# A change to a kernel

A Trainium2 kernel in raw Bass. Each change is traced through the code before it is run; then its result is given, and at the end why.

## The inputs

From the reference program:

~~~python
D_MODEL = 1024
BATCH = 1
SEQ = 512
DEPTH = 1
GRID_W = 64
CTX_LEN = 256
N_BRANCH = 4
MIX_WIDTH = D_MODEL // N_BRANCH
POOL_WINDOWS = (2, 4, 8, 16)
POOL_GROUPS = len(POOL_WINDOWS)
FNET_GROUPS = 4
HYENA_ORDER = 2
HYENA_BANDS = 16
HYENA_POS_DIM = 1 + 2 * HYENA_BANDS
HYENA_FILTER_HIDDEN = 64
HYENA_DECAY_TARGET = 1e-2
HYENA_FAST_DECAY = 0.3
HYENA_SLOW_DECAY = 1.5
HYENA_DECAY_SHIFT = 0.05
SHORT_CONV = 3
NA_HEAD_DIM = 64
NA_HEADS = MIX_WIDTH // NA_HEAD_DIM
NA_WIN_H = 8
NA_WIN_W = 16
FFN_HIDDEN = 2816
EPS = 1e-6
NEG_INF = -1e30
POOL_OFF = 0
FNET_OFF = POOL_OFF + MIX_WIDTH
HYENA_OFF = FNET_OFF + MIX_WIDTH
NA_OFF = HYENA_OFF + 3 * MIX_WIDTH
GATE_OFF = NA_OFF + 3 * MIX_WIDTH
IN_WIDTH = GATE_OFF + N_BRANCH * D_MODEL
N_MIXERS = 2
N_META = 16
FOX_HEADS = 16
FOX_HEAD_DIM = D_MODEL // FOX_HEADS
FOX_Q_BLOCK = 128
HGRN_EXPAND = 128
HGRN_HEADS = D_MODEL // HGRN_EXPAND
HGRN_DK = HGRN_EXPAND
HGRN_DV = D_MODEL // HGRN_HEADS
HGRN_CHUNK = 64
def setup_inputs(seed=0):
    out = dict(first_inputs(seed))
    for name, value in second_inputs(seed + 1).items():
        if name != "x":
            out[name + "_2"] = value
    return out
def setup_inputs(seed=0):
    import zlib
    import numpy as np
    out = dict(_drawn_inputs(seed))
    spreads = {}
    factors = {'ctx': 3.453,
     'b_mod': 4.329,
     'norm1_g': 8.0,
     'norm2_g': 7.646,
     'pool_scale': 8.0,
     'hyena_conv_b': 8.0,
     'hyena_filt_w1': 5.405,
     'hyena_filt_b1': 8.0,
     'hyena_filt_w2': 5.805,
     'hyena_filt_b2': 8.0,
     'hyena_filt_w3': 5.415,
     'hyena_filt_b3': 8.0,
     'hyena_freq': 8.0,
     'na_rpb': 8.0,
     'ffn_conv_b': 8.0,
     'attn_norm_2': 8.0,
     'ffn_norm_2': 3.906,
     'final_norm_2': 2.888,
     'fox_q_norm_2': 8.0,
     'fox_k_norm_2': 8.0}
    for name, (base, spread) in spreads.items():
        noise = np.random.default_rng([zlib.crc32(name.encode()), seed]).standard_normal(out[name].shape)
        drawn = base * np.exp(spread * noise) if base else spread * noise
        out[name] = jnp.asarray(drawn.astype(out[name].dtype))
    for name, factor in factors.items():
        out[name] = (out[name] * factor).astype(out[name].dtype)
    return out
~~~

## The kernel

This version passes the check below. Parts that the changes do not touch are left out, as marked.

~~~python
import math
import numpy as np
import concourse.bass as bass
from concourse import mybir
from concourse.alu_op_type import AluOpType as ALU
F32 = mybir.dt.float32
F32R = mybir.dt.float32r
ACT = mybir.ActivationFunctionType
AX = mybir.AxisListType
L = 512
NT = 528
D = 1024
EPS = 1e-6
PHASES = []
NPE = [0]
TWO_PI = 2.0 * math.pi
C1 = 6.28125
C2 = 0.0019350051879882812
C3 = TWO_PI - C1 - C2
MAGIC = 12582912.0
VEC = [("b_mod", 48), ("norm1_g", 8), ("norm2_g", 8), ("pool_scale", 2), ("conv_w", 18), ("conv_b", 6),
       ("skip", 4), ("fconv_w", 66), ("fconv_b", 22), ("final_g", 8), ("attn_g", 8), ("ffn_g", 8),
       ("final2_g", 8), ("cc", 16), ("q_g", 1), ("k_g", 1), ("f_b1", 1), ("f_b2", 1), ("f_freq", 1),
       ("fox_b", 1)]
VOFF = {}
NV = 0
# ... lines 27 to 30 left out
    def __init__(self, fn, waits, sem, amount):
        self.fn, self.waits, self.sem, self.amount = fn, waits, sem, amount
        self.used = False
        self.value = 0
class Queue:
    def __init__(self, sem):
        self.sem, self.items, self.last = sem, [], None
    def put(self, fn, after=(), chain=True, sem=None, amount=1):
        waits = [t for t in after if t is not None]
        if chain and self.last is not None:
            waits.append(self.last)
        for t in waits:
            t.used = True
        tok = Tok(fn, waits, sem or self.sem, amount)
        self.items.append(tok)
        self.last = tok
        return tok
    def count(self, totals):
        for t in self.items:
            if t.used or t.amount == 16:
                totals[id(t.sem)] = totals.get(id(t.sem), 0) + t.amount
                t.value = totals[id(t.sem)]
    def emit(self, eng):
        seen = {}
# ... lines 55 to 65 left out
def build(nc, A, out):
    U8 = 1024
    base = (nc.sbuf_base + 31) // 32 * 32
    def sbt(name, shape, dt, off):
        return nc.alloc_sbuf_tensor_at(name, shape, dt, offset=base + off)
    PS = nc.alloc_psum_tensor("PS", [128, 4096], F32)
    def bank(b, n=512, p0=0, p1=128, off=0):
        return PS[p0:p1, b * 512 + off:b * 512 + off + n]
    def sem(name):
        return nc.alloc_semaphore(name)
    PE, V, S, G, SP = (Queue(sem(n)) for n in ("s_pe", "s_dve", "s_act", "s_pool", "s_sp"))
    def mm(o, l, r, start, stop, after=()):
        NPE[0] += 2 if l.dtype == F32 else 1
        return PE.put(lambda e: e.matmul(o, l, r, start=start, stop=stop), after, chain=False)
    def tr(o, i, ident, after=()):
        NPE[0] += 1
        return PE.put(lambda e: e.transpose(o, i, ident), after, chain=False)
    def act(o, i, f, after=(), bias=None, scale=1.0, accum=None):
        kw = {} if bias is None else {"bias": bias}
        if accum is not None:
            kw["accum_out"] = accum
        return S.put(lambda e: e.activation(o, i, f, scale=scale, **kw), after)
    def tt(o, a, b, op, after=(), q=None):
        return (q or V).put(lambda e: e.tensor_tensor(o, a, b, op), after)
    def ts(o, a, s1, s2, op0, op1=None, after=(), q=None):
        if op1 is None:
            return (q or V).put(lambda e: e.tensor_scalar(o, a, s1, None, op0), after)
        return (q or V).put(lambda e: e.tensor_scalar(o, a, s1, s2, op0, op1), after)
    def stt(o, a, s, b, op0, op1, after=()):
        return V.put(lambda e: e.scalar_tensor_tensor(o, a, s, b, op0, op1), after)
    def cp(o, a, after=(), q=None):
        return (q or V).put(lambda e: e.tensor_copy(o, a), after)
    def rcp(o, a, after=()):
        return V.put(lambda e: e.reciprocal(o, a), after)
    def rmax(o, a, after=(), negate=False):
        return V.put(lambda e: e.tensor_reduce(o, a, AX.X, ALU.max, negate=negate), after)
    def memset(q, o, v, after=()):
        return q.put(lambda e: e.memset(o, v), after)
    nload = [0]
    def load(dst, src, after=(), q=None):
        nload[0] += 1
        s = sem(f"ld{nload[0]}")
        return (q or SP).put(lambda e: e.dma_start(dst, src), after, chain=False, sem=s, amount=16)
    VT = sbt("VT", [128, NV], F32, 0)
    ID = sbt("ID", [128, 128], F32, 1024 + 128)
    ONE = sbt("ONE", [128, 128], F32, 1664)
    MASK = sbt("MASK", [128, 128], F32, 2176)
    MODT = sbt("MODT", [128, 96], F32, 2688)
    SM = sbt("SM", [128, 256], F32, 3072)
    CACT = sbt("CACT", [128, 16], F32, 4096)
    CTMP = sbt("CTMP", [128, 16], F32, 4160)
    RST = sbt("RST", [128, 528], F32, 4224)
    FIX = 6400
    assert NV * 4 <= 1152
    WS = sbt("WS", [128, 3, 2048], F32, FIX)
    WH = sbt("WH", [128, 2, 2048], F32R, FIX + 24 * U8)
    WL = sbt("WL", [128, 2, 2048], F32R, FIX + 40 * U8)
    XO = FIX + 56 * U8
    XH = sbt("XH", [128, 8, NT], F32R, XO)
    XL = sbt("XL", [128, 8, NT], F32R, XO + 16896)
    SQ = sbt("SQ", [128, 8, NT], F32, XO + 16896)
    ZO = XO + 33792
    HH = sbt("HH", [128, 22, L], F32R, ZO)
    HL = sbt("HL", [128, 22, L], F32R, ZO + 45056)
    X = sbt("X", [128, 8, L], F32, ZO + 90112)
    TO = ZO + 90112 + 16384
    T = [sbt(f"T{i}", [128, L], F32, TO + 2048 * i) for i in range(3)]
    assert base + TO + 3 * 2048 <= nc.sbuf_usable_end, (base + TO + 6144, nc.sbuf_usable_end)
    def vec(name, i=0, p0=0, p1=128):
        c = VOFF[name] + i
        return VT[p0:p1, c:c + 1]
    A1, AC, A2, AF, QG, MOD1 = 0, 8, 16, 24, 32, 40
    t_vec = load(VT[:, :], A["vecs"])
    t_id = load(ID[:, :], A["ident"])
    t_mask = load(MASK[:, :], A["causal"])
    t_one = memset(G, ONE[:, :], 1.0)
    w_in = A["w_in"].rearrange("(k p) n -> p k n", p=128)
    w_mod = A["w_mod"].rearrange("(k p) n -> p k n", p=128)
    w_br = A["w_branch"].rearrange("(k p) n -> p k n", p=128)
    w_out = A["w_out"].rearrange("(k p) n -> p k n", p=128)
    w_up = A["ffn_w_up"].rearrange("(k p) n -> p k n", p=128)
    w_dn = A["ffn_w_down"].rearrange("(k p) n -> p k n", p=128)
    f_in = A["fox_w_in"].rearrange("(k p) n -> p k n", p=128)
    f_out = A["fox_w_out"].rearrange("(k p) n -> p k n", p=128)
    u_in = A["ffn_w_in"].rearrange("(k p) n -> p k n", p=128)
    u_out = A["ffn_w_out"].rearrange("(k p) n -> p k n", p=128)
    chunks = []
    def cols(w, c, n, raw=False, k0=0, k1=8):
        chunks.append((raw, k1 - k0, n, [(0, w[:, k0:k1, c:c + n])]))
    for i in range(8):
        cols(w_mod, 256 * i, 256, raw=True)
    for i in range(8):
        cols(w_in, 256 * i, 256)
    for dd in range(4):
        for b in range(4):
            cols(w_in, 2048 + b * 1024 + dd * 256, 256)
            cols(w_mod, 256 * (8 + 4 * dd + b), 256, raw=True)
        cols(w_br, dd * 256, 256)
    for i in range(4):
        cols(w_out, 256 * i, 256)
    for f in range(22):
        chunks.append((False, 8, 256, [(0, w_up[:, :, 128 * f:128 * f + 128]),
                                       (128, w_up[:, :, 2816 + 128 * f:2816 + 128 * f + 128])]))
    for m in range(8):
        for h in range(2):
            cols(w_dn, 128 * m, 128, k0=11 * h, k1=11 * h + 11)
    for i in range(16):
        cols(f_in, 256 * i, 256)
    cols(f_in, 4096, 16)
    for i in range(4):
        cols(f_out, 256 * i, 256)
    for f in range(22):
        chunks.append((False, 8, 256, [(0, u_in[:, :, 128 * f:128 * f + 128]),
                                       (128, u_in[:, :, 2816 + 128 * f:2816 + 128 * f + 128])]))
    for m in range(8):
        for h in range(2):
            cols(u_out, 128 * m, 128, k0=11 * h, k1=11 * h + 11)
    s_ws = [[sem(f"s_ws{i}_{j}") for j in range(2)] for i in range(3)]
    class Stream:
        def __init__(self):
            self.at = -1
            self.loaded = 0
            self.split = 0
            self.landed = {}
            self.left = {}
            self.conv = {}
            self.nconv = 0
            self.done = {}
            self.place = {}
        def loads(self):
            while self.loaded < len(chunks):
                j = self.loaded
                if j >= 3 and j - 3 not in self.left:
                    return
                raw, nk, n, parts = chunks[j]
                after = self.left[j - 3] if j >= 3 else []
                view = WS[:, j % 3, 0:nk * n].rearrange("p (k n) -> p k n", k=nk)
                toks = []
                for x, (c, src) in enumerate(parts):
                    w = src.shape[2]
                    dst = view[:, :, c:c + w]
                    toks.append(SP.put(lambda e, dst=dst, src=src: e.dma_start(dst, src), after, chain=False,
                                       sem=s_ws[j % 3][x], amount=16))
                self.landed[j] = toks
                self.loaded += 1
        def convert(self, j):
            raw, nk, n, parts = chunks[j]
            if raw or j in self.conv:
                return
            q = self.nconv
            self.place[j] = q % 2
            old = self.done.get(q - 2)
            size = nk * n
            src = WS[:, j % 3, 0:size]
            h = act(WH[:, q % 2, 0:size], src, ACT.Copy, after=[*self.landed[j], old])
            lo = tt(WL[:, q % 2, 0:size], src, WH[:, q % 2, 0:size].bitcast(F32), ALU.subtract, after=[h, old])
            self.conv[j] = (h, lo, q)
            self.left[j] = [h, lo]
            self.nconv += 1
        def next(self):
            if self.at >= 0:
                if self.at in self.conv:
                    self.done[self.conv[self.at][2]] = PE.last
                elif self.at not in self.left:
                    self.left[self.at] = [PE.last]
            self.at += 1
            j = self.at
            self.loads()
            self.convert(j)
            if j + 1 < len(chunks):
                if j + 1 in self.landed:
                    self.convert(j + 1)
            self.loads()
            raw, nk, n, parts = chunks[j]
            if raw:
                v = WS[:, j % 3, 0:nk * n].rearrange("p (k n) -> p k n", k=nk)
                return v, None, self.landed[j]
            s = self.place[j]
            vh = WH[:, s, 0:nk * n].rearrange("p (k n) -> p k n", k=nk)
            vl = WL[:, s, 0:nk * n].rearrange("p (k n) -> p k n", k=nk)
            return vh, vl, [self.conv[j][0], self.conv[j][1]]
    W = Stream()
    free = {b: [] for b in range(8)}
    t_rst = [None]
    ring = [0]
    def take(b):
        r = free[b]
        free[b] = []
        return r
    def nextbank(banks=(0, 1, 2)):
        ring[0] += 1
        return banks[ring[0] % len(banks)]
    def prod(o, terms, after=(), first=True, last=True):
        n = len(terms)
        for i, (lh, ll, rh, rl) in enumerate(terms):
            t = mm(o, lh, rh, first and i == 0, False, after if i == 0 else ())
            t = mm(o, lh, rl, False, False)
            t = mm(o, ll, rh, False, last and i == n - 1)
        return t
    def prod32(o, terms, after=()):
        n = len(terms)
        for i, (l, r) in enumerate(terms):
            t = mm(o, l, r, i == 0, i == n - 1, after if i == 0 else ())
        return t
    def split(hi, lo, full, after=()):
        h = act(hi, full, ACT.Copy, after=after)
        l = tt(lo, full, hi.bitcast(F32), ALU.subtract, after=[h, *after])
        return [h, l]
    def rms_stats(sq, after, src, n, c0, stat, ready=()):
        blocks = [(x, min(128, n - x)) for x in range(0, n, 128)]
        nb, w = len(blocks), blocks[0][1]
        fr = [t for i in range(nb) for t in take(3 + i)]
        for k in range(8):
            s = act(sq[:, k, c0:c0 + n], src(k), ACT.Square, after=[*after[k], *(ready if k == 0 else ())])
            for i, (x, w) in enumerate(blocks):
                t = mm(bank(3 + i, 1, p1=w), sq[:, k, c0 + x:c0 + x + w], ONE[:, 0:1], k == 0, k == 7,
                       [s, t_one, *fr] if i == 0 else ())
        sums = PS[0:w, 1536:1536 + 512 * nb].rearrange("p (i c) -> p i c", c=512)[:, :, 0]
        s = act(stat[0:w, 0:nb], sums, ACT.Sqrt, after=[t, t_eps], bias=SM[0:w, 255:256], scale=1.0 / D)
        for i in range(nb):
            free[3 + i] = [s]
        r = rcp(stat[0:w, 0:nb], stat[0:w, 0:nb], after=[s])
        b = 3
        fr = take(b)
        for i, (x, w) in enumerate(blocks):
            v = ts(RST[0:w, x:x + w], ID[0:w, 0:w], stat[0:w, i:i + 1], None, ALU.mult, after=[t_id, t_rst[0]])
            t = mm(bank(b, w, off=x), ONE[0:w, :], RST[0:w, x:x + w], True, True, [v, *fr])
        t_rst[0] = t
        return b, t
    def rms_apply(st, src, n, c0, scales, shifts, dst, sq, ready=(), full=False):
        b, t = st
        toks = []
        late = None
        for k in range(8):
            cell = dst(k) if full else sq[:, k, c0:c0 + n]
            v = stt(cell, src(k), scales(k), bank(b, n), ALU.mult, ALU.mult, after=[t, *ready])
            if full:
                toks.append([v])
                continue
            hi, lo = dst(k)
            if shifts is None:
                h = act(hi, cell, ACT.Copy, after=[v, *ready])
                now = lambda hi=hi, lo=lo, h=h, cell=cell: toks.append(
                    [h, tt(lo, cell, hi.bitcast(F32), ALU.subtract, after=[h])])
            else:
                h = act(hi, cell, ACT.Identity, after=[v, *ready], bias=shifts(k))
                now = lambda hi=hi, lo=lo, h=h, cell=cell, k=k: toks.append(
                    [h, stt(lo, cell, shifts(k), hi.bitcast(F32), ALU.add, ALU.subtract, after=[h])])
            if late:
                late()
            late = now
        free[b] = [v]
        if late:
            late()
        return toks
    def prodk(outs, terms_of, after, ready_k):
        for k in range(8):
            for x, o in enumerate(outs):
                lh, ll, rh, rl = terms_of[x][k]
                w = [*after, *ready_k[k]] if x == 0 else ()
                mm(o, lh, rh, k == 0, False, w)
                mm(o, lh, rl, False, False)
                t = mm(o, ll, rh, False, k == 7)
        return t
    t_eps = memset(G, SM[:, 255:256], EPS)
    def mark(name):
        PHASES.append((name, NPE[0]))
    cc0 = VOFF["cc"]
    s = act(CACT[:, :], VT[:, cc0:cc0 + 16], ACT.Silu, after=[t_vec])
    t_cact = s
    CA = CACT[:, :].rearrange("p (j k) -> p j k", j=2)
    MT = MODT[:, :].rearrange("p (m j) -> p m j", j=2)
    MODB = 7
    t_mod = {}
    def modchunk(i):
        w, _, ready = W.next()
        fr = take(MODB)
        for m in range(2):
            for k in range(8):
                t = mm(bank(MODB, 2, off=2 * (2 * i + m)), w[:, k, 128 * m:128 * m + 128], CA[:, :, k],
                       k == 0, k == 7, [*ready, t_cact, *fr] if k == 0 else ())
        for m in range(2):
            mb = 2 * i + m
            v = ts(MODT[:, 2 * mb:2 * mb + 2], bank(MODB, 2, off=2 * mb), vec("b_mod", mb), None, ALU.add,
                   after=[t, t_vec])
            t_mod[mb] = v
        free[MODB] = [v]
    MACC = sbt("MACC", [128, 256], F32, ZO + 111 * U8)
    def modchunk_v(i):
        w, _, ready = W.next()
        for k in range(8):
            if k == 0:
                v = ts(MACC[:, :], w[:, k, :], CACT[:, k:k + 1], None, ALU.mult, after=[*ready, t_cact, *t_macc])
            else:
                v = stt(MACC[:, :], w[:, k, :], CACT[:, k:k + 1], MACC[:, :], ALU.mult, ALU.add)
        W.left[W.at] = [v]
        def rest():
            fr = take(MODB)
            for m in range(2):
                t = mm(bank(MODB, 1, off=m), MACC[:, 128 * m:128 * m + 128], ONE[:, 0:1], True, True, [v, *fr])
            t_macc[:] = [t]
            o = MODT[:, 4 * i:4 * i + 4].rearrange("p (m j) -> p m j", j=2)[:, :, 0]
            u = tt(o, bank(MODB, 2), VT[:, 2 * i:2 * i + 2], ALU.add, after=[t])
            free[MODB] = [u]
            t_mod[2 * i] = t_mod[2 * i + 1] = u
        return rest
    t_macc = []
    mark("hyena filters")
    def zone(name, shape, dt, k):
        return sbt(name, shape, dt, ZO + int(k * U8))
    KR = zone("KR", [128, 4, L], F32, 0)
    KI = zone("KI", [128, 4, L], F32, 8)
    FC = zone("FC", [128, 4, 1024], F32, 16)
    FH = zone("FH", [128, 4, 2, L], F32, 32)
    FP = zone("FP", [128, 4, L], F32, 48)
    FM = zone("FM", [128, 4, L], F32, 56)
    FD = zone("FD", [128, 4, 256], F32, 64)
    FW3 = zone("FW3", [65, 1024], F32, 68)
    FT = zone("FT", [33, L], F32, 72)
    FW1 = zone("FW1", [33, 64], F32, 74)
    FW2 = zone("FW2", [64, 64], F32, 74.25)
    FA = zone("FA", [64, L], F32, 75)
    FK = zone("FK", [64, L], F32, 77)
    FS1 = zone("FS1", [65, L], F32, 79)
    FAB = zone("FAB", [128, 2, L], F32, 81)
    FN = zone("FN", [128, 2, 256], F32, 85)
    l_ft = load(FT[:, :], A["feats"])
    l_w1 = load(FW1[:, :], A["filt_w1"])
    l_w2 = load(FW2[:, :], A["filt_w2"])
    l_w3 = load(FW3[:, :], A["filt_w3"])
    l_fd = load(FD[:, :, :], A["decay"].rearrange("(k p) n -> p k n", p=128))
    W.loads()
    xsrc = A["xT"].rearrange("(k p) n -> p k n", p=128)
    l_x = load(X[:, :, :], xsrc, q=S)
    l_fc = load(FC[:, :, :], A["dft"].rearrange("(k p) n -> p k n", p=128), q=S)
    def sine(o, pre, bname, after, busy=()):
        a = ts(FA[:, :], pre, vec(bname, 0, 0, 64), vec("f_freq", 0, 0, 64), ALU.add, ALU.mult,
               after=[*after, *busy, t_vec])
        ts(FK[:, :], FA[:, :], 1.0 / TWO_PI, MAGIC, ALU.mult, ALU.add)
        ts(FK[:, :], FK[:, :], -MAGIC, None, ALU.add)
        for c in (C1, C2, C3):
            stt(FA[:, :], FK[:, :], -c, FA[:, :], ALU.mult, ALU.add)
        c = ts(FA[:, :], FA[:, :], 3.1415925, -3.1415925, ALU.min, ALU.max)
        s = act(o, FA[:, :], ACT.Sin, after=[c])
        return a, s
    one_row = memset(G, FS1[64:65, :], 1.0)
    modchunk(0)
    t = mm(bank(3, p1=64), FW1[:, :], FT[:, :], True, True, [l_ft, l_w1])
    _, s1 = sine(FS1[0:64, :], bank(3, p1=64), "f_b1", [t])
    modchunk(1)
    modchunk(2)
    xk = lambda k: X[:, k, :]
    t = mm(bank(4, p1=64), FW2[:, :], FS1[0:64, :], True, True, [s1, l_w2])
    _, s2 = sine(FS1[0:64, :], bank(4, p1=64), "f_b2", [t], [s1])
    free[3] = free[4] = [s2]
    modchunk(3)
    ST = SM[:, 240:252]
    xst = rms_stats(SQ, [[l_x]] * 8, xk, L, 0, ST)
    absb = [5, 6]
    tabs = [None, None]
    hs = {}
    for p in range(4):
        for o in range(2):
            b = nextbank()
            t = mm(bank(b), FS1[:, 128 * p:128 * p + 128], FW3[:, 512 * o:512 * o + 512], True, True,
                   [s2, one_row, l_w3, *take(b)])
            hv = FH[:, p, o, :]
            v = tt(hv.rearrange("p (d c) -> p d c", d=2), bank(b).rearrange("p (d c) -> p d c", d=2),
                   FD[:, p, :].unsqueeze(1).broadcast_to([128, 2, 256]), ALU.mult, after=[t, l_fd])
            free[b] = [v]
            i = (2 * p + o) % 2
            s = act(FAB[:, i, :], hv, ACT.Abs, after=[v, tabs[i]])
            tabs[i] = mm(bank(absb[o]), ONE[:, :], FAB[:, i, :], p == 0, p == 3, [s, t_one, *take(absb[o])])
            hs[p, o] = v
        modchunk(4 + p)
    z0 = memset(V, FH[0:1, 0, :, 256:512], 0.0, after=[s])
    for o in range(2):
        c = cp(FN[:, o, :], bank(absb[o], 256), after=tabs)
        c = stt(FN[:, o, :], FN[:, o, :], EPS, bank(absb[o], 256, off=256), ALU.add, ALU.add)
        c = rcp(FN[:, o, :], FN[:, o, :])
        free[absb[o]] = [c]
    hm = {}
    for p in range(4):
        for o in range(2):
            hf, hb = FH[:, p, o, 0:256], FH[:, p, o, 256:512]
            tt(FP[:, p, 256 * o:256 * o + 256], hf, hb, ALU.add)
            hm[p] = tt(FM[:, p, 256 * o:256 * o + 256], hf, hb, ALU.subtract)
    mark("modulation of the first norm")
    CTX = zone("CTX", [128, 8, 256], F32, 16)
    g1 = VOFF["norm1_g"]
    for j, col in ((0, A1), (1, AC)):
        v = ts(SM[:, col:col + 8], MT[:, 8:16, j], 1.0, None, ALU.add)
        v = tt(SM[:, col:col + 8], SM[:, col:col + 8], VT[:, g1:g1 + 8], ALU.mult)
    t_a1 = v
    def scal(col):
        return lambda k: SM[:, col + k:col + k + 1]
    def vecs(name):
        return lambda k: vec(name, k)
    def modcol(part, j=0):
        return lambda k: MT[:, 8 * part + k, j:j + 1]
    def xdst(c0, n):
        return lambda k: (XH[:, k, c0:c0 + n], XL[:, k, c0:c0 + n])
    xn = rms_apply(xst, xk, L, 0, scal(A1), modcol(0), xdst(0, L), SQ, [t_a1])
    FNF = FN[:, :, :].rearrange("p o c -> p (o c)")
    for j in range(4):
        for kind, (src, dst) in enumerate(((FP, KR), (FM, KI))):
            b = nextbank((0, 1, 2))
            t = prod32(bank(b), [(FC[:, s_, 512 * kind + 128 * j:512 * kind + 128 * j + 128], src[:, s_, :])
                                 for s_ in range(4)], [l_fc, hm[3], *take(b)])
            v = stt(dst[:, j, :], bank(b), 1.0 / 512.0, FNF, ALU.mult, ALU.mult, after=[t])
            free[b] = [v]
    t_filter = v
    t_fpe = t
    l_ctx = load(CTX[:, :, :], A["ctxT"].rearrange("(k p) n -> p k n", p=128), after=[t_fpe], q=G)
    HCH = zone("HCH", [128, 8, 256], F32R, 24)
    HCL = zone("HCL", [128, 8, 256], F32R, 32)
    SQC = zone("SQC", [128, 8, 256], F32, 72)
    def ctxnorm():
        st = rms_stats(SQC, [[l_ctx]] * 8, lambda k: CTX[:, k, :], 256, 0, ST, [t_fpe])
        return rms_apply(st, lambda k: CTX[:, k, :], 256, 0, scal(AC), modcol(0, 1),
                         lambda k: (HCH[:, k, :], HCL[:, k, :]), SQC, [t_a1, t_fpe])
    def terms(w, wl, c, n=128, tok=(0, L), XX=(XH, XL), nk=8, k0=0):
        return [(w[:, k, c:c + n], wl[:, k, c:c + n], XX[0][:, k0 + k, tok[0]:tok[1]],
                 XX[1][:, k0 + k, tok[0]:tok[1]]) for k in range(nk)]
    def terms_t(w, wl, tok, XX=(XH, XL)):
        return [(XX[0][:, k, tok[0]:tok[1]], XX[1][:, k, tok[0]:tok[1]], w[:, k, :], wl[:, k, :])
                for k in range(8)]
    def flat(x):
        return [t for y in x for t in y]
    mark("projections")
    YH = zone("YH", [128, 8, L], F32R, 72)
    YL = zone("YL", [128, 8, L], F32R, 88)
    PU = zone("PU", [128, 2, NT], F32, 47.75)
    FU = zone("FU", [128, 2, L], F32, 43.75)
    HV = zone("HV", [128, 6, L], F32, 52)
# ... lines 501 to 503 left out
    KC = zone("KC", [128, 2, 256], F32, 16)
    VC = zone("VC", [128, 2, 256], F32, 18)
    m1 = memset(G, PU[:, :, 0:8], 0.0, [t_filter, t_fpe])
    m2 = memset(G, PU[:, :, 520:528], 0.0)
    def conv3(dst, src, w, bias, after):
        a = act(dst, src, ACT.Identity, after=after, bias=bias, scale=w[1])
        stt(dst[:, 1:L], src[:, 0:L - 1], w[0], dst[:, 1:L], ALU.mult, ALU.add, [a])
        return stt(dst[:, 0:L - 1], src[:, 1:L], w[2], dst[:, 0:L - 1], ALU.mult, ALU.add)
    pj = {}
    for i in range(8):
        w, wl, ready = W.next()
        if i < 7:
            if i == 0:
# ... lines 517 to 519 left out
            for m in range(2):
# ... lines 521 to 525 left out
                if i == 0:
                    pj["pool", m] = v = cp(PU[:, m, 8:520], bank(b), [t, m2])
                elif i == 1:
                    pj["fnet", m] = v = act(FU[:, m, :], bank(b), ACT.Copy, [t, t_z])
                elif i < 5:
                    c = 2 * (i - 2) + m
                    pj["hy", c] = v = conv3(HV[:, c, :], bank(b), [vec("conv_w", 6 * x + c) for x in range(3)],
                                            vec("conv_b", c), [t, t_fpe])
                elif i == 5:
                    pj["q", m] = v = act(Q1[:, m, :], bank(b), ACT.Copy, [t], scale=0.125)
# ... lines 536 to 560 left out
    def half(m):
        return 64 * (m % 2), 64 * (m % 2) + 64
    mark("fourier mixer")
    CLS = zone("CLS", [128, 4, 1024], F32, 24)
    CC = zone("CC", [128, 256], F32, 110.25)
    AB = zone("AB", [128, 4, 2, 256], F32, 88)
    l_cls = load(CLS[:, :, :], A["four_l"].rearrange("(k p) n -> p k n", p=128), [t_pe_proj], G)
    l_cc = load(CC[:, :], A["four_c"], [t_pe_proj], G)
    ab = {}
    for tb in range(4):
        b = nextbank()
        fr = take(b)
        for fb in range(2):
            t = mm(bank(b, 256, off=256 * fb), FU[:, fb, 128 * tb:128 * tb + 128], CC[:, :], True, True,
                   [l_cc, pj["fnet", 0], pj["fnet", 1], *fr])
        ab[tb] = v = cp(AB[:, tb, :, :].rearrange("p f n -> p (f n)"), bank(b), [t, pj["fnet", 1]])
        free[b] = [v]
    ysplit = {}
    for fb in range(2):
        b = nextbank()
        t = prod32(bank(b), [(AB[:, tb, fb, 128 * x:128 * x + 128], CLS[:, tb, 512 * x:512 * x + 512])
                             for tb in range(4) for x in range(2)], [l_cls, ab[3], *take(b)])
        v = cp(T[0][:, :], bank(b), [t])
        free[b] = [v]
        ysplit["f", fb] = [T, v, t]
        if fb == 0:
            a0 = v
            cpx = cp(T[1][:, :], T[0][:, :], [v])
        else:
            t_fn = t
# ... lines 591 to 596 left out
    PR = zone("PR", [128, 2, L], F32, 36)
    CNT = zone("CNT", [128, 2, L], F32, 96)
    PW = zone("PW", [128, 2, 128], F32, 111.25)
    l_cnt = load(CNT[:, :, :], A["inv_cnt"], [t_pe_proj], G)
    l_pw = load(PW[:, :, :], A["pool_wd"], [t_pe_proj], G)
    for m in range(2):
        v = tt(P2[:, m, 1:528], PU[:, m, 0:527], PU[:, m, 1:528], ALU.add, [pj["pool", 0], pj["pool", 1], t_fn, m2])
# ... lines 604 to 606 left out
    tt(PR[64:128, 1, :], P8[64:128, 4:516], P8[64:128, 12:524], ALU.add)
    cp(PR[0:64, 0, :], P2[0:64, 0, 8:520])
    cp(PR[64:128, 0, :], P4[64:128, 0, 8:520])
    cp(PR[0:64, 1, :], P8[0:64, 8:520])
# ... lines 611 to 616 left out
        free[b] = [c]
        t_ps = split(YH[:, m, :], YL[:, m, :], T[m][:, :], [c, t_fn])
    mark("hyena mixer")
    DM = zone("DM", [128, 4, 1024], F32, 24)
    ZT = zone("ZT", [128, 4, 256], F32, 43.75)
    ZS = zone("ZS", [128, 4, L], F32, 80)
    YP = zone("YP", [128, 4, L], F32, 96)
# ... lines 624 to 627 left out
    for n in range(2):
# ... lines 629 to 638 left out
        for j in range(4):
            b = nextbank()
            fr = take(b)
            for kind in range(2):
                for s_ in range(4):
                    t = mm(bank(b, 256, off=256 * kind), DM[:, s_, 512 * kind + 128 * j:512 * kind + 128 * j + 128],
                           ZT[:, s_, :], s_ == 0, s_ == 3, [l_dm, t_zt, *fr])
            a = act(ZS[:, j, :], bank(b), ACT.Copy, [t, t_fs[1], t_ps[1]])
            free[b] = [a]
# ... lines 648 to 651 left out
            tt(tp, zs, ks, ALU.mult)
            tt(YP[:, j, 0:256], YP[:, j, 0:256], tp, ALU.subtract)
            tt(YP[:, j, 256:512], zc, ks, ALU.mult)
            tt(tp, zs, kc, ALU.mult)
            t_yp = tt(YP[:, j, 256:512], YP[:, j, 256:512], tp, ALU.add)
        for cb in range(2):
            b = nextbank((5, 6))
            t = prod32(bank(b), [(YP[:, j, 256 * x + 128 * cb:256 * x + 128 * cb + 128],
                                  DM[:, j, 512 * x:512 * x + 512]) for j in range(4) for x in range(2)],
                       [t_yp, *take(b)])
            v = stt(Z1[:, cb, :] if n == 0 else T[cb][:, :], zsrc[:, cb, :], vec("skip", 2 * n + cb), bank(b),
                    ALU.mult, ALU.add, [t, t_ps[0]])
            free[b] = [v]
# ... lines 665 to 674 left out
    TR = zone("TR", [64, 60, 64], F32, 0)
    BM = zone("BM", [128, 4, 896], F32, 24)
    BAND = zone("BAND", [128, 64], F32, 38)
    JJ = zone("JJ", [64, 2, 128], F32, 38.5)
    NTP = [zone(f"NTP{i}", [128, 768], F32, 52 + 3 * i) for i in range(3)]
    NPT = [zone(f"NPT{i}", [128, 6, 128], F32, 40 + 3 * i) for i in range(2)]
    AT = zone("AT", [128, 4, 4], F32, 49)
    l_tr = load(TR[:, :, :], A["rpb_rows"], [t_yp], G)
    l_bd = load(BAND[:, :], A["band"], [t_hpe], G)
    l_jj = load(JJ[:, :, :], A["flip"], [t_hpe], G)
    t_bm = None
    for h in range(4):
# ... lines 687 to 700 left out
        def part_c(n):
            values(n, done[n])
            finish(n)
# ... lines 704 to 714 left out
    def softmax(tile, w, stat, extra, after):
        m = rmax(stat[:, 0:1], tile[:, 0:w], after, negate=True)
        e = act(tile[:, 0:w], tile[:, 0:w], ACT.Exp, [m], bias=stat[:, 0:1], accum=stat[:, 1:2])
        rcp(stat[:, 2:3], stat[:, 1:2], [e])
        return ts(tile[:, 0:w], tile[:, 0:w], stat[:, 2:3], None, ALU.mult)
    pe_tr = {}
    pv_last = {}
    def na_scores(n):
        h, i = n // 4, n % 4
        b = (0, 4)[n % 2]
        a0, a1 = half(h)
        q = Q1[a0:a1, h // 2, 128 * i:128 * i + 128]
        fr = [*take(b), *take(b + 1), pj["q", h // 2], pj["k", h // 2], pj["kc", h // 2]]
        mm(bank(b), q, K1[a0:a1, h // 2, :], True, True, fr)
        return mm(bank(b + 1, 256), q, KC[a0:a1, h // 2, :], True, True)
    def na_soften(n, t):
        h, i = n // 4, n % 4
        b = (0, 4)[n % 2]
        tile = NTP[n % 3]
        old = pe_tr.get(n - 3)
        s0 = 64 * (6 - 2 * i)
        v = tt(tile[:, 0:512], bank(b), BM[:, h, s0:s0 + 512], ALU.add, [t, t_bm, old, t_hs[0]])
        c = cp(tile[:, 512:768], bank(b + 1, 256))
        free[b] = [c]
        free[b + 1] = [c]
        return softmax(tile, 768, AT[:, n % 4, :], None, [])
    def na_pt(n, p):
        fr = [*take(2), *take(3), p]
        for c in range(6):
            t = tr(PS[:, 1024 + 128 * c:1152 + 128 * c], NTP[n % 3][:, 128 * c:128 * c + 128], ID[:, :], fr)
        pe_tr[n] = t
        s = act(NPT[n % 2][:, :, :].rearrange("p c q -> p (c q)"), PS[:, 1024:1792], ACT.Copy,
                [t, pv_last.get(n - 2)])
        free[2] = free[3] = [s]
        return s
    def na_values(n, ready):
        h, i = n // 4, n % 4
        a0, a1 = half(h)
        b = 6 + h // 2
        fr = [ready, *take(b), *[pj["v", c] for c in range(4)], pj["vc", 1]]
        for c in range(6):
            v = V1[:, c, 64 * h:64 * h + 64] if c < 4 else VC[:, c - 4, 64 * h:64 * h + 64]
            t = mm(PS[a0:a1, 512 * b + 128 * i:512 * b + 128 * i + 128], v, NPT[n % 2][:, c, :], c == 0, c == 5,
                   fr if c == 0 else ())
        pv_last[n] = t
    def na_finish(n):
        if n % 8 != 7:
            return
        m = n // 8
        c = act(T[m][:, :], bank(6 + m), ACT.Copy, [pv_last[n], *t_hs])
        free[6 + m] = [c]
        split(YH[:, 6 + m, :], YL[:, 6 + m, :], T[m][:, :], [c])
    attention(16, na_scores, na_soften, None, na_pt, na_values, na_finish)
    t_y = [S.last, V.last]
    t_na_pe = PE.last
    mark("gates and branches")
    GT = [zone("GT0", [128, 8, L], F32, 0), zone("GT1", [128, 8, L], F32, 48)]
    MGH = zone("MGH", [128, 8, L], F32R, 16)
    MGL = zone("MGL", [128, 8, L], F32R, 32)
    gt_free = [[t_na_pe, *t_y], [t_na_pe, *t_y]]
    mg = []
    later = []
    allb = (0, 1, 2)
    for dd in range(4):
        g = GT[dd % 2]
        tg = {}
        for b4 in range(4):
            w, wl, ready = W.next()
            for m in range(2):
                b = nextbank(allb)
                t = prod(bank(b), terms(w, wl, 128 * m), [*ready, *take(b)])
                tg[b4, m] = s = act(g[:, 2 * b4 + m, :], bank(b), ACT.Sigmoid, [t, *gt_free[dd % 2]])
                free[b] = [s]
                if later:
                    later.pop()()
            later.append(modchunk_v(8 + 4 * dd + b4))
        w, wl, ready = W.next()
        for m in range(2):
            for b4 in range(4):
                b = nextbank(allb)
                t = prod(bank(b), [(w[:, 2 * b4 + x, 128 * m:128 * m + 128], wl[:, 2 * b4 + x, 128 * m:128 * m + 128],
                                    YH[:, 2 * b4 + x, :], YL[:, 2 * b4 + x, :]) for x in range(2)],
                         [*ready, *t_y, *take(b)])
                gg = g[:, 2 * b4 + m, :]
                v = tt(gg if b4 else T[m][:, :], gg, bank(b), ALU.mult, [t, tg[b4, m], *mg[-2:]])
                free[b] = [v]
                if b4:
                    v = tt(T[m][:, :], T[m][:, :], gg, ALU.add)
            mg += split(MGH[:, 2 * dd + m, :], MGL[:, 2 * dd + m, :], T[m][:, :], [v, t_na_pe])
        gt_free[dd % 2] = [v]
    later.pop()()
    g2 = VOFF["norm2_g"]
    v = ts(SM[:, A2:A2 + 8], MT[:, 32:40, 0], 1.0, None, ALU.add)
    t_a2 = tt(SM[:, A2:A2 + 8], SM[:, A2:A2 + 8], VT[:, g2:g2 + 8], ALU.mult)
    t_br = PE.last
    l_x2 = load(X[:, :, :], xsrc, [t_br], G)
    mark("output projection, residual")
    x1 = []
    for i in range(4):
        w, wl, ready = W.next()
        for m in range(2):
            b = nextbank(allb)
            k = 2 * i + m
            t = prod(bank(b), terms(w, wl, 128 * m, XX=(MGH, MGL)), [*ready, *mg, *take(b)])
            v = stt(X[:, k, :], bank(b), modcol(2)(k), X[:, k, :], ALU.mult, ALU.add, [t, l_x2])
            free[b] = [v]
            x1.append([v])
# ... lines 822 to 824 left out
    def ffn_up(xn, c0, conv):
        out = []
        for f in range(22):
            w, wl, ready = W.next()
            bs = [nextbank(allb), nextbank(allb)]
            ts_ = []
# ... lines 831 to 836 left out
            if conv:
                c = conv3(T[0][:, :], bank(bs[1]), [vec("fconv_w", 22 * x + f) for x in range(3)],
                          vec("fconv_b", f), [ts_[1], *out[-4:]])
                s = act(f1, T[0][:, :], ACT.Silu, [c, *out[-4:]])
                v = tt(f1, f1, bank(bs[0]), ALU.mult, [s, ts_[0]])
# ... lines 842 to 850 left out
    def ffn_down(hid, gate, after):
        res = []
        for k in range(8):
            b = nextbank(allb)
            fr = take(b)
            for h in range(2):
                w, wl, ready = W.next()
                t = prod(bank(b), terms(w, wl, 0, XX=(HH, HL), nk=11, k0=11 * h), [*ready, *hid, *fr],
                         first=h == 0, last=h == 1)
            if gate is None:
                v = tt(X[:, k, :], X[:, k, :], bank(b), ALU.add, [t])
            else:
                v = stt(X[:, k, :], bank(b), gate(k), X[:, k, :], ALU.mult, ALU.add, [t])
            free[b] = [v]
            res.append([v])
        return res
    META = sbt("META", [128, 8, 16], F32, ZO + 110 * U8 + 256)
    l_meta = load(META[:, :, :], A["metaT"].rearrange("(k p) n -> p k n", p=128), [t_bm], G)
    mark("up1")
    hid = ffn_up(xn, 0, True)
    t_upe = PE.last
    mark("down1")
# ... lines 873 to 876 left out
    mark("norms3")
    h1 = rms_apply(rms_stats(SQ, x2, xk, L, 16, ST, [t_upe]), xk, L, 16, vecs("final_g"), None, xk, SQ, full=True)
    xn = rms_apply(rms_stats(SQ, h1, xk, L, 16, ST), xk, L, 16, vecs("attn_g"), None, xdst(16, L), SQ)
    mark("forgetting attention")
    QT = zone("QT", [128, 8, L], F32, 0)
    KT = zone("KT", [128, 8, NT], F32, 16)
    VF = zone("VF", [128, 5, 1024], F32, 32.5)
    FG = zone("FG", [128, 8, L], F32, 52.5)
    NCK = [zone(f"NCK{i}", [128, NT], F32, 68.5 + 2.125 * i) for i in range(2)]
    FTP = [zone(f"FTP{i}", [128, NT], F32, 72.75 + 2.125 * i) for i in range(3)]
    FPT = [zone(f"FPT{i}", [128, 5, 128], F32, 79.25 + 2.5 * i) for i in range(2)]
    CT = zone("CT", [16, NT], F32, 84.25)
    CQ = zone("CQ", [128, 4, 16], F32, 86.5)
    E16 = zone("E16", [128, 8, 16], F32, 87)
    E2 = zone("E2", [16, 8, 128], F32, 68.5)
    FB = zone("FB", [16, NT], F32, 79.25)
    FE = zone("FE", [16, NT], F32, 81.5)
    FO = zone("FO", [16, NT], F32, 72.75)
    KQ = zone("KQ", [16, NT], F32, 74.875)
    BT = sbt("BT", [128, 4, 4], F32, ZO + 110 * U8 + 768)
    t_dn = PE.last
    l_e16 = load(E16[:, :, :], A["e16"], [t_dn], G)
    l_e2 = load(E2[:, :, :], A["e2"], [t_dn], G)
    qg = ts(SM[:, QG:QG + 1], vec("q_g"), 0.125, None, ALU.mult)
    fox_k = {}
    SQQ = [FTP[2], zone("SQQ1", [128, NT], F32, 81.75)]
# ... lines 903 to 925 left out
        w, wl, ready = W.next()
# ... lines 927 to 943 left out
    free[7] = [tqn]
    for i in range(4):
        w, wl, ready = W.next()
# ... lines 947 to 960 left out
    free[6] = free[7] = [tkn]
# ... lines 962 to 964 left out
        w, wl, ready = W.next()
# ... lines 966 to 973 left out
        w, wl, ready = W.next()
# ... lines 975 to 980 left out
    w, wl, ready = W.next()
    fr = [*take(4), *take(5)]
# ... lines 983 to 986 left out
    free[4] = free[5] = [v]
# ... lines 988 to 993 left out
    fr = take(0)
# ... lines 995 to 997 left out
    free[0] = [t_cq]
# ... lines 999 to 1006 left out
    NB = 6
    def fx_nck(h):
        fr = [*take(0), *take(1)]
        mm(PS[:, 496:512], ID[0:16, h:h + 1].broadcast_to([16, 128]), CT[:, 0:16], True, True, [t_ct, *fr])
        t = mm(bank(1), ID[0:16, h:h + 1].broadcast_to([16, 128]), CT[:, 16:NT], True, True)
        s = act(NCK[h % 2][:, :], PS[:, 496:1024], ACT.Copy, [t, prev_h.get(h - 2), tkn])
        free[0] = free[1] = [s]
        nck[h] = s
    def fx_scores(n):
        h, i = units[n]
        if i == 0:
            fx_nck(h)
        a0, a1 = half(h)
        b = 2
        q = QT[a0:a1, h // 2, 128 * i:128 * i + 128]
        w = 128 * (i + 1)
        fr = [*take(b), *take(b + 1), tqn, tkn]
        mm(PS[:, 512 * b + 496:512 * b + 512], q, KT[a0:a1, h // 2, 0:16], True, True, fr)
        return mm(bank(b + 1, w), q, KT[a0:a1, h // 2, 16:16 + w], True, True)
    def fx_soften(n, t):
        h, i = units[n]
        tile = FTP[n % 3]
        w = 16 + 128 * (i + 1)
        v = stt(tile[:, 0:w], PS[:, 1520:1520 + w], CQ[:, i, h:h + 1], NCK[h % 2][:, 0:w], ALU.add, ALU.add,
                [t, nck[h], t_cq, pe_tr.get(n - 3)])
        free[2] = free[3] = [v]
        if i == 3:
            prev_h[h] = v
        v = tt(tile[:, w - 128:w], tile[:, w - 128:w], MASK[:, :], ALU.add, [t_mask])
        return softmax(tile, w, BT[:, n % 4, :], None, [])
    def fx_pt(n, p):
        h, i = units[n]
        fr = [*take(4), *take(5), p]
# ... lines 1040 to 1047 left out
        free[4] = free[5] = [s]
        return s
    def fx_values(n, ready):
        h, i = units[n]
        a0, a1 = half(h)
        b = 6 + (h // 2) % 2
        fr = [ready, *take(b), *tv]
        o = PS[a0:a1, 512 * b + 128 * i:512 * b + 128 * i + 128]
        for c in range(i + 1):
            mm(o, VF[:, c, 64 * h:64 * h + 64], FPT[n % 2][:, c, :], c == 0, False, fr if c == 0 else ())
        pv_last[n] = mm(o, VF[0:16, i + 1, 64 * h:64 * h + 64], FPT[n % 2][0:16, 4, :], False, True)
    t_xo = []
    def fx_finish(n):
        h, i = units[n]
        if i != 3 or h % 2 == 0:
            return
        m = h // 2
        v = tt(T[m % 2][:, :], bank(6 + m % 2), FG[:, m, :], ALU.mult, [pv_last[n], tgt[m], *t_xo[-4:]])
        free[6 + m % 2] = [v]
        t_xo.extend(split(XH[:, m, 16:NT], XL[:, m, 16:NT], T[m % 2][:, :], [v, t_last_proj]))
# ... lines 1068 to 1071 left out
        w, wl, ready = W.next()
# ... lines 1073 to 1101 left out
        def _(e):
            PE.emit(e)
        @block.vector
        def _(e):
            V.emit(e)
        @block.scalar
        def _(e):
            S.emit(e)
        @block.gpsimd
        def _(e):
            G.emit(e)
        @block.sync
        def _(e):
            SP.emit(e)
            for s, v in end:
                e.wait_ge(s, v)
def constants():
# ... lines 1119 to 1122 left out
    dft = np.concatenate([np.cos(ang), np.sin(ang)], 1)
# ... lines 1124 to 1139 left out
    tt = np.arange(L)
# ... lines 1141 to 1148 left out
    band = np.tile(np.where(ok, 0.0, -1e30), (2, 1))
# ... lines 1150 to 1164 left out
def pack(x):
    A = {}
    vecs = np.zeros((128, NV), np.float32)
    def put(name, a):
        vecs[:a.shape[0], VOFF[name]:VOFF[name] + a.shape[1]] = a
    def cols(a):
        return a.reshape(-1, 128).T
    put("b_mod", cols(x["b_mod"][0]))
# ... lines 1173 to 1217 left out
def kernel(**inputs):
# ... lines 1219 to 1225 left out
    for name, a in arrays.items():
        a = np.ascontiguousarray(a)
        feed[f"in_{name}"] = a
        aps[name] = nc.dram_tensor(f"in_{name}", a.shape, _mybir.dt.from_np(a.dtype), kind="ExternalInput").ap()
    out = nc.dram_tensor("out_0", (D, L), _mybir.dt.float32, kind="ExternalOutput").ap()
# ... lines 1231 to 1234 left out
~~~

## The check

Each version is built for the chip and then run in the instruction-level simulator with its race detector on. The run must end, and the outputs must be finite and agree with the reference within bounds. A version can fail by a data race, a semaphore race, a deadlock, NaN or inf, wrong values, a read of memory that it has not written, or a refusal by the build. The simulator fills memory that was never written with NaN and refuses most reads of bytes that still belong to an earlier tile.

## Change 1, to the kernel above

~~~diff
--- before.py
+++ after.py
@@ -159,7 +159,6 @@
     for dd in range(4):
         for b in range(4):
             cols(w_in, 2048 + b * 1024 + dd * 256, 256)
-            cols(w_mod, 256 * (8 + 4 * dd + b), 256, raw=True)
         cols(w_br, dd * 256, 256)
     for i in range(4):
         cols(w_out, 256 * i, 256)
@@ -328,6 +327,9 @@
                 t = mm(o, ll, rh, False, k == 7)
         return t
     t_eps = memset(G, SM[:, 255:256], EPS)
+    t_macc = []
+    t_mrow = [[], []]
+    MROW = [sbt(f"MROW{i}", [2, 256], F32, ZO + (110 + i) * U8) for i in range(2)]
     def mark(name):
         PHASES.append((name, NPE[0]))
     cc0 = VOFF["cc"]
@@ -339,26 +341,41 @@
     t_mod = {}
     def modchunk(i):
         w, _, ready = W.next()
-        fr = take(MODB)
-        for m in range(2):
-            for k in range(8):
-                t = mm(bank(MODB, 2, off=2 * (2 * i + m)), w[:, k, 128 * m:128 * m + 128], CA[:, :, k],
-                       k == 0, k == 7, [*ready, t_cact, *fr] if k == 0 else ())
-        for m in range(2):
-            mb = 2 * i + m
-            v = ts(MODT[:, 2 * mb:2 * mb + 2], bank(MODB, 2, off=2 * mb), vec("b_mod", mb), None, ALU.add,
-                   after=[t, t_vec])
-            t_mod[mb] = v
-        free[MODB] = [v]
+        b = MODB - i % 2
+        fr = take(b)
+        for k in range(8):
+            t = mm(bank(b, 256, p1=2), CA[:, :, k], w[:, k, :], k == 0, k == 7,
+                   [*ready, t_cact, *fr] if k == 0 else ())
+        mrow = MROW[i % 2]
+        row = cp(mrow[:, :], bank(b, 256, p1=2), after=[t, *t_mrow[i % 2]])
+        def rest():
+            for m in range(2):
+                t = mm(bank(b, 2, off=256 + 2 * m), mrow[:, 128 * m:128 * m + 128], ID[0:2, 0:2], True, True,
+                       [row, t_id])
+            t_mrow[i % 2] = [t]
+            for m in range(2):
+                mb = 2 * i + m
+                v = ts(MODT[:, 2 * mb:2 * mb + 2], bank(b, 2, off=256 + 2 * m), vec("b_mod", mb), None, ALU.add,
+                       after=[t, t_vec])
+                t_mod[mb] = v
+            free[b] = [v]
+        return rest
     MACC = sbt("MACC", [128, 256], F32, ZO + 111 * U8)
+    MSRC = sbt("MSRC", [128, 2, 4, 256], F32, ZO + 64 * U8)
+    l_ms = [None, None]
+    def mload(i, h, after):
+        src = A["w_mod"][512 * h:512 * h + 512, 256 * i:256 * i + 256].rearrange("(k p) n -> p k n", p=128)
+        l_ms[h] = load(MSRC[:, h, :, :], src, [after], G)
     def modchunk_v(i):
-        w, _, ready = W.next()
-        for k in range(8):
-            if k == 0:
-                v = ts(MACC[:, :], w[:, k, :], CACT[:, k:k + 1], None, ALU.mult, after=[*ready, t_cact, *t_macc])
-            else:
-                v = stt(MACC[:, :], w[:, k, :], CACT[:, k:k + 1], MACC[:, :], ALU.mult, ALU.add)
-        W.left[W.at] = [v]
+        for h in range(2):
+            for k in range(4):
+                cc = CACT[:, 4 * h + k:4 * h + k + 1]
+                if h + k == 0:
+                    v = ts(MACC[:, :], MSRC[:, h, k, :], cc, None, ALU.mult, after=[l_ms[h], t_cact, *t_macc])
+                else:
+                    v = stt(MACC[:, :], MSRC[:, h, k, :], cc, MACC[:, :], ALU.mult, ALU.add, after=[l_ms[h]])
+            if i < 23:
+                mload(i + 1, h, v)
         def rest():
             fr = take(MODB)
             for m in range(2):
@@ -369,7 +386,6 @@
             free[MODB] = [u]
             t_mod[2 * i] = t_mod[2 * i + 1] = u
         return rest
-    t_macc = []
     mark("hyena filters")
     def zone(name, shape, dt, k):
         return sbt(name, shape, dt, ZO + int(k * U8))
@@ -396,8 +412,9 @@
     l_fd = load(FD[:, :, :], A["decay"].rearrange("(k p) n -> p k n", p=128))
     W.loads()
     xsrc = A["xT"].rearrange("(k p) n -> p k n", p=128)
-    l_x = load(X[:, :, :], xsrc, q=S)
-    l_fc = load(FC[:, :, :], A["dft"].rearrange("(k p) n -> p k n", p=128), q=S)
+    one_row = memset(G, FS1[64:65, :], 1.0)
+    l_x = load(X[:, :, :], xsrc, W.landed[1], q=G)
+    l_fc = load(FC[:, :, :], A["dft"].rearrange("(k p) n -> p k n", p=128), W.landed[2], q=G)
     def sine(o, pre, bname, after, busy=()):
         a = ts(FA[:, :], pre, vec(bname, 0, 0, 64), vec("f_freq", 0, 0, 64), ALU.add, ALU.mult,
                after=[*after, *busy, t_vec])
@@ -408,20 +425,24 @@
         c = ts(FA[:, :], FA[:, :], 3.1415925, -3.1415925, ALU.min, ALU.max)
         s = act(o, FA[:, :], ACT.Sin, after=[c])
         return a, s
-    one_row = memset(G, FS1[64:65, :], 1.0)
-    modchunk(0)
     t = mm(bank(3, p1=64), FW1[:, :], FT[:, :], True, True, [l_ft, l_w1])
     _, s1 = sine(FS1[0:64, :], bank(3, p1=64), "f_b1", [t])
-    modchunk(1)
-    modchunk(2)
+    r = modchunk(0)
+    r2 = modchunk(1)
+    r()
     xk = lambda k: X[:, k, :]
     t = mm(bank(4, p1=64), FW2[:, :], FS1[0:64, :], True, True, [s1, l_w2])
     _, s2 = sine(FS1[0:64, :], bank(4, p1=64), "f_b2", [t], [s1])
     free[3] = free[4] = [s2]
-    modchunk(3)
+    r = modchunk(2)
+    r2()
+    r2 = modchunk(3)
+    r()
     ST = SM[:, 240:252]
+    r2()
+    r2 = None
     xst = rms_stats(SQ, [[l_x]] * 8, xk, L, 0, ST)
-    absb = [5, 6]
+    absb = [4, 5]
     tabs = [None, None]
     hs = {}
     for p in range(4):
@@ -437,19 +458,21 @@
             s = act(FAB[:, i, :], hv, ACT.Abs, after=[v, tabs[i]])
             tabs[i] = mm(bank(absb[o]), ONE[:, :], FAB[:, i, :], p == 0, p == 3, [s, t_one, *take(absb[o])])
             hs[p, o] = v
-        modchunk(4 + p)
-    z0 = memset(V, FH[0:1, 0, :, 256:512], 0.0, after=[s])
+        if p == 0:
+            memset(V, FH[0:1, 0, :, 256:512], 0.0, after=[s])
+        for o in range(2):
+            hf, hb = FH[:, p, o, 0:256], FH[:, p, o, 256:512]
+            tt(FP[:, p, 256 * o:256 * o + 256], hf, hb, ALU.add)
+            hm = tt(FM[:, p, 256 * o:256 * o + 256], hf, hb, ALU.subtract)
+        if r2:
+            r2()
+        r2 = modchunk(4 + p)
+    r2()
     for o in range(2):
         c = cp(FN[:, o, :], bank(absb[o], 256), after=tabs)
         c = stt(FN[:, o, :], FN[:, o, :], EPS, bank(absb[o], 256, off=256), ALU.add, ALU.add)
         c = rcp(FN[:, o, :], FN[:, o, :])
         free[absb[o]] = [c]
-    hm = {}
-    for p in range(4):
-        for o in range(2):
-            hf, hb = FH[:, p, o, 0:256], FH[:, p, o, 256:512]
-            tt(FP[:, p, 256 * o:256 * o + 256], hf, hb, ALU.add)
-            hm[p] = tt(FM[:, p, 256 * o:256 * o + 256], hf, hb, ALU.subtract)
     mark("modulation of the first norm")
     CTX = zone("CTX", [128, 8, 256], F32, 16)
     g1 = VOFF["norm1_g"]
@@ -471,7 +494,7 @@
         for kind, (src, dst) in enumerate(((FP, KR), (FM, KI))):
             b = nextbank((0, 1, 2))
             t = prod32(bank(b), [(FC[:, s_, 512 * kind + 128 * j:512 * kind + 128 * j + 128], src[:, s_, :])
-                                 for s_ in range(4)], [l_fc, hm[3], *take(b)])
+                                 for s_ in range(4)], [l_fc, hm, *take(b)])
             v = stt(dst[:, j, :], bank(b), 1.0 / 512.0, FNF, ALU.mult, ALU.mult, after=[t])
             free[b] = [v]
     t_filter = v
@@ -774,6 +797,8 @@
     gt_free = [[t_na_pe, *t_y], [t_na_pe, *t_y]]
     mg = []
     later = []
+    for h in range(2):
+        mload(8, h, t_na_pe)
     allb = (0, 1, 2)
     for dd in range(4):
         g = GT[dd % 2]
~~~

### Trace

1. The hunks, in order.
   - Chunk list: the 16 raw `w_mod` entries leave the `dd` loop.
   - `t_macc` moves up. `t_mrow` and `MROW` ([2,256] at ZO+110 KiB and ZO+111 KiB) are new.
   - `modchunk` uses bank `7 - i % 2`, output [2,256], a row copy, and a deferred `rest` that writes columns 256..259.
   - `MSRC` (8 KiB at ZO+64 KiB) and `mload` on G are new; `modchunk_v` reads `MSRC`.
   - `one_row` moves up, and the loads of X and FC move from S to G with waits on `W.landed`.
   - Calls of `modchunk` are reordered, and `absb` becomes [4, 5].
   - The row-zero memset and FP/FM move into the `p` loop; `hm` becomes one token.
   - Two `mload(8, h, t_na_pe)` calls come before the gates.

2. Does the stream stay in step? The list now holds 8 raw chunks, 8 `w_in` chunks, then per `dd` four `w_in` and one `w_br`. The code calls `W.next()` once per `b4` and once for `w_br`, and the new `modchunk_v` makes no call. `W.left[W.at] = [v]` goes with its chunk. Every chunk from 8 on is now converted, so `left[j]` is `[h, lo]`. The old reader `q-2` is stored in `done` at the start of `next()`, before `convert(j + 1)`. The counts agree.

3. Is the new product right? `CA[:, :, k]` is a [128,2] stationary operand and `w[:, k, :]` is [128,256], so the output is [2,256]: row j, column n. `rest` multiplies `mrow[:, 128m:128m+128]` ([2,128]) by `ID[0:2, 0:2]`, giving [128,2] with columns j. It lands at `MODT[:, 2*mb:2*mb+2]`, the same (m j) layout as before. Both are fp32 products into PSUM within one bank. `t_id` is waited for, and `mrow` is written by `row` first.

4. Do `has_written` bits suffer? A `first_mm` clears bits over the whole bank for its quadrants, not data, as the PSUM page of the Trainium skill puts it. The eight accumulating matmuls are issued with nothing between them. The `rest` matmuls are single groups on columns 256..259, after `row` has copied 0..255. The two `start=True` writes lose nothing, because neither accumulates later.

5. Banks by hand.
   - mod(0): bank 7. mod(1): bank 6. `r()` sets `free[7]`. mod(2) takes 7. `r2()` sets `free[6]`. mod(3) takes 6. `r()` and `r2()` follow.
   - `rms_stats` takes 3, 4, 5, 6, and `free[6]` is then the last V read of mod(3). Had `r2()` come after it, that wait would be missing; it comes before.
   - Its Sqrt sets `free[3..6]`. Bank 3 is taken again for the broadcast and held until `rms_apply`.
   - Loop: filters on 0, 1, 2; sums on 4, 5; mod(4) on 7, mod(5) on 6 (waits for Sqrt), mod(6) on 7 after rest(4) ran at p=1, mod(7) on 6 after rest(5) ran at p=2. The final `r2()` frees 6.
   - The sums of abs no longer use 6, and modulation never uses 4 or 5.
   V reads in `rest` wait for `t`, the second matmul; TensorE matmuls complete in program order, so the first is done too. No two engines meet in one bank here.

6. `MROW` reuse: the copy of mod(i+2) waits for `t_mrow[i % 2]`, set by rest(i). For i=0..5 the rest runs before that copy is traced. mod(4) copies over row 0 after rest(2), and mod(7) over row 1 after rest(5). The list is never stale.

7. `MROW` overlaps: row 1 is at 111..112 KiB, exactly `MACC`; row 0 shares bytes with CC (110.25), META and BT; PW covers 111.25..112.25. Does anything overwrite a row still being read? CC and PW load after `t_pe_proj`, a PE token later than all `rest` matmuls. META waits for `t_bm`, computed much later in attention setup. The first `MACC` write has empty `t_macc`, but waits for `l_ms[0]`, whose DMA waits for `t_na_pe`. PE reads of MROW1 and PW precede that token. The top stays at 112.25 KiB, already used by PW, so no new space is needed.

8. `MSRC` size: 2·4·256·4 = 8192 bytes, 64..72 KiB. At the gates the live zones are GT0 0..16, MGH 16..32, MGL 32..48, GT1 48..64, YH 72..88, YL 88..104. The band is free. Q1, K1 and V1 have left-out addresses; all printed readers of them are PE matmuls up to `t_na_pe`, for which the first DMA waits. That token also follows the last softmax on V and the last copy on S, and both queues are chained, so old writers are finished.

9. Who overwrites `MSRC` later? HL spans 44..88 KiB in `ffn_up`. The last reads are V instructions of modchunk_v(23), before the final `later.pop()()`. The lines that write HL are partly left out; they consume `xn`, which descends through V results issued after those reads. The order holds.

10. Refill races, by hand. i=8, h=0: four V ops wait `l_ms[0]`; then `mload(9, 0, v)` waits for the k=3 read, and the V chain covers k=0..2. h=1 is the same on the other half. i=9 waits for the new tokens. i=23 reads and issues none. Each load has its own semaphore, so two flights never share a count. That is 2 + 30 = 32 extra semaphores; the printed loads and queues are some dozens, under the 256 on the core, of which some are reserved. The source rows 512h.. pair with `CACT[:, 4h+k]`, where j=0 occupies columns 0..7, so the sum is complete.

11. Deadlock? G issues the mloads in order, the first two waiting for `t_na_pe` and each later one on V work whose inputs are earlier mloads. `l_x2` sits behind them and waits `t_br`. PE needs V's gate products, which follow modchunk_v ops fed by earlier G entries. No arrow points backwards.

12. X and FC on G: `W.loads()` has already filled `landed[0..2]`. G waits for `s_ws[1][0] >= 16`. Could chunk 4's increment meet that wait first? Chunk 4's DMA waits for `left[1]`, PE work that itself waited for chunk 1, so the count is 16 before 32 can begin. The same holds for chunk 2 and chunk 5. The wait lost is the S chain behind these loads; the X reads carry `[l_x]` and the FC reads carry `l_fc`, so no reader relied on the chain. `one_row` is before the blocking waits, and its user waits for it.

13. Early memset: at p=0, after both `o` passes, it waits for the last `s`; the S chain covers the first Abs. It clears row 0 of block 0, before FP/FM of p=0 read it on chained V. FH of other p is never touched by it. `hm` is the last FM write at p=3, later than all others on V, so `prod32` sees everything. FP 48..64 including FM overlaps no live zone then.

14. Weighing: no fault was found. The riskiest new access is the first G write into `MSRC` over attention operands, closed by `mload(8, h, t_na_pe)`; next is bank 6 shared with `rms_stats`, closed by the `r2()` placed before it. Residual doubt lies in left-out zones and lines. The forecast is a pass.

Verdict before the run: it passes the check (chance of passing: 88 in 100).

### Result

The version passed the check.

## Why change 1 passed

A near version failed with a data race:

~~~text
RaceCondition: Serialization hazard (Pool instruction with Q7 core 4 writing SBUF partitions 64-79 then Pool instruction with Q7 core 0 writing SBUF partitions 64-79): the earlier instruction is Pool instruction #6 and engine Pool is only synchronized with Pool instructions through #5 when the current instruction issues; two Q7 cores both reading, or both writing, the same 16 SBUF partitions at the same time can corrupt data and hang the Pool engine (seen on trn2 hardware). Make the Pool engine wait for the earlier instruction's completion before it issues the current one.
Earlier instruction:
[cut]
~~~

From that version to this one:

~~~diff
--- before.py
+++ after.py
@@ -413,4 +413,5 @@
     W.loads()
     xsrc = A["xT"].rearrange("(k p) n -> p k n", p=128)
+    one_row = memset(G, FS1[64:65, :], 1.0)
     l_x = load(X[:, :, :], xsrc, W.landed[1], q=G)
     l_fc = load(FC[:, :, :], A["dft"].rearrange("(k p) n -> p k n", p=128), W.landed[2], q=G)
@@ -425,5 +426,4 @@
         s = act(o, FA[:, :], ACT.Sin, after=[c])
         return a, s
-    one_row = memset(G, FS1[64:65, :], 1.0)
     t = mm(bank(3, p1=64), FW1[:, :], FT[:, :], True, True, [l_ft, l_w1])
     _, s1 = sine(FS1[0:64, :], bank(3, p1=64), "f_b1", [t])
~~~

The fragile place is `one_row = memset(G, FS1[64:65, :], 1.0)`. It starts at partition 64, so Q7 core 0 writes partitions 64-79. The 128-partition `t_eps = memset(G, SM[:, 255:256], EPS)` gives that block to core 4.

The rule that two cores writing the same 16 partitions need a completion wait comes from the message. The Trainium skill's GPSIMD page adds that consecutive Pool instructions are no barrier between cores.

The ordering comes from `put`: `if chain and self.last is not None` waits only for `self.last`, and `load` uses `chain=False` yet still becomes `last`. In this version `one_row` directly follows `t_eps` on G, so its chain wait names it.

In the near version the G loads of X and FC stand between. `one_row` then waits for the FC load, which never waited for `t_eps`. The message's instruction #6 is likely the `t_eps` memset; the printed part does not name it. In the original kernel those loads used `q=S`, so `t_eps` was still G's last token.

The next printed Pool compute write, `m1`, carries `t_filter`, which descends through `s2` and the filter matmul that waits for `one_row`. `emit` is left out, but the pass fits this reading.

On a chip. No chip run of this version is shown, and a pass in the simulator leaves that open.

The trace in hindsight. The forecast was right. Steps 2 to 13 cleared the banks, row reuse and refills, but the moved memset got only one line in step 12: "`one_row` is before the blocking waits, and its user waits for it". That is true, yet it omits the reason that decides the near version: the chain wait on `t_eps` between two Q7 cores. One clause is false: step 8 says that `t_na_pe` follows "the last copy on S". The copy of `bank(6 + m)` in `na_finish(15)` waits for `pv_last[n]`, which is that same last PE token, and the `split` comes after it. Both run after `t_na_pe`, but they write `T[m]`, `YH` and `YL`, outside 64..72 KiB, so the conclusion stands. Step 7 rested on the left-out line that sets `t_pe_proj`, step 8 on left-out zone addresses, and step 9 on left-out `ffn_up` lines; the pass settles those doubts for the simulator only.

To carry over. When DMA issues are moved onto a Pool queue whose chain waits only for the last token, check each later Pool compute instruction for a completion wait on the earlier one, above all where their start partitions differ and the same 16 partitions fall to different Q7 cores.
